# A change to a kernel

A Trainium2 kernel in Tile. Each change is traced through the code before it is run; then its result is given, and at the end why.

## The inputs

From the reference program:

~~~python
D_MODEL = 1024
BATCH = 1
SEQ = 512
DEPTH = 2
DEC_BATCH = 8
DEC_SEQ = 4
PAST_LEN = 4096
PAGE_SIZE = 128
N_MIXERS = 2
N_SSD_LAYERS = (DEPTH + 1) // 2
N_HGRN_LAYERS = DEPTH // 2
SSD_EXPAND = 2
SSD_D_INNER = SSD_EXPAND * D_MODEL
SSD_HEAD_DIM = 64
SSD_N_HEADS = SSD_D_INNER // SSD_HEAD_DIM
SSD_N_GROUPS = 4
SSD_HEADS_PER_GROUP = SSD_N_HEADS // SSD_N_GROUPS
SSD_D_STATE = 128
SSD_CONV_W = 4
SSD_GN = SSD_N_GROUPS * SSD_D_STATE
SSD_CONV_DIM = SSD_D_INNER + 2 * SSD_GN
SSD_IN_DIM = SSD_D_INNER + SSD_CONV_DIM + SSD_N_HEADS
SSD_CHUNK = 64
HGRN_EXPAND = 128
HGRN_N_HEADS = D_MODEL // HGRN_EXPAND
HGRN_DK = HGRN_EXPAND
HGRN_DV = D_MODEL // HGRN_N_HEADS
HGRN_F = HGRN_N_HEADS * HGRN_DK
HGRN_IN_DIM = 2 * HGRN_F + 2 * D_MODEL
HGRN_CHUNK = 32
LB_FLOOR = 1e-20
D_FF = 4 * D_MODEL
EPS = 1e-5
kernel_name = 'hybrid_ssd_hgrn2_decoder_step'
~~~

The reference program's inputs, by name, type and shape:

~~~text
x_prompt: float32 [1, 512, 1024]
x_sample: float32 [8, 4, 1024]
state_ssd_conv: float32 [1, 8, 3, 3072]
state_ssd_ssm: float32 [1, 8, 32, 64, 128]
state_hgrn: float32 [1, 8, 8, 128, 128]
norm_mix_w: float32 [2, 1024]
norm_mlp_w: float32 [2, 1024]
norm_f_w: float32 [1024]
ssd_w_in: float32 [1, 1024, 5152]
ssd_conv_w: float32 [1, 4, 3072]
ssd_conv_b: float32 [1, 3072]
ssd_dt_bias: float32 [1, 32]
ssd_a_log: float32 [1, 32]
ssd_d: float32 [1, 32]
ssd_norm_w: float32 [1, 2048]
ssd_w_out: float32 [1, 2048, 1024]
hgrn_w_in: float32 [1, 1024, 4096]
hgrn_lb_raw: float32 [1, 1024]
hgrn_norm_w: float32 [1, 1024]
hgrn_w_out: float32 [1, 1024, 1024]
mlp_w_up: float32 [2, 1024, 4096]
mlp_w_down: float32 [2, 4096, 1024]
~~~

## The kernel

This version passes the check below. Parts that the changes do not touch are left out, as marked.

~~~python
from contextlib import ExitStack
import numpy as np
import concourse.bass as bass
import concourse.tile as tile
from concourse import mybir
from concourse._compat import with_exitstack
F32 = mybir.dt.float32
F32R = mybir.dt.float32r
I32 = mybir.dt.int32
AF = mybir.ActivationFunctionType
ALU = mybir.AluOpType
ADD, SUB, MUL, MAX, MIN = ALU.add, ALU.subtract, ALU.mult, ALU.max, ALU.min
P = 128
D = 1024
KT = D // P
NP_ = 512
NS = 32
T = NP_ + NS
HF = T // 2
SEQS = 8
EPS = 1e-5
G = 4
def _order(text):
    seen, found = {}, []
    for x in text.split():
        n, x = (int(x[0]), x[1:]) if x[0].isdigit() else (1, x)
        for _ in range(n):
            j = seen.get(x, 0)
            seen[x] = j + 1
            found.append((x[0], int(x[1]), j))
    return found
ORDER = _order("4z0 6i0 6i1 4z1 3i2 o0 i2 o0 i2 o0 i2 o0 2i3 o1 i3 o1 i3 o1 i3 o1 i3 4z2 4z3 4o2 4o3")
PACE = (1.1, 0.9, 1.4, 0.8)
PACE_LEVELS, PACE_STATES = 1.8, 1.6
U_SSD_IN = 0
U_SSD_OUT = U_SSD_IN + 40
U_MLP = U_SSD_OUT + 16
U_HGRN_IN = U_MLP + 64
U_HGRN_OUT = U_HGRN_IN + 32
U_MLP2 = U_HGRN_OUT + 8
N_UNITS = U_MLP2 + 64
SLOTS = (("p1", 0), ("p2", 1), ("n6", 3), ("q7", 4), ("n5", 6), ("p3", 9), ("q4", 12))
MLP_GROUPS = 4
# ... lines 44 to 47 left out
    def slots():
        found = sorted((7 * i + t, name, u) for i, u in enumerate(pairs) for name, t in SLOTS)
        return [x[1:] for x in found]
# ... lines 51 to 66 left out
V_CONVB = 40
V_CONVW = 64
V_D = 160
V_SSDN = 176
V_HGRNN = 192
V_LB = 200
N_VEC = 208
@with_exitstack
def trunk(ctx: ExitStack, tc: tile.TileContext, io):
    nc = tc.nc
    PS = bass.MemoryType.PSUM
    const = ctx.enter_context(tc.tile_pool(name="const", bufs=1))
    pers = ctx.enter_context(tc.tile_pool(name="pers", bufs=1))
    wraw = ctx.enter_context(tc.tile_pool(name="wraw", bufs=3))
    wcv = ctx.enter_context(tc.tile_pool(name="wcv", bufs=4))
    psb = ctx.enter_context(tc.tile_pool(name="psb", bufs=2, space=PS))
    psm = ctx.enter_context(tc.tile_pool(name="psm", bufs=4, space=PS))
    dram = ctx.enter_context(tc.tile_pool(name="dram", bufs=1, space=bass.MemoryType.DRAM))
    xa = pers.tile([P, KT, T], F32, name="x")
    x = [xa[:, k] for k in range(KT)]
    vec = const.tile([P, N_VEC], F32, name="vec")
    ident = const.tile([P, P], F32, name="ident")
    ones = const.tile([P, 2], F32, name="ones")
    nc.vector.memset(ones, 1.0)
    warm = const.tile([P, 2], F32, name="warm")
    nc.scalar.activation(warm, ones, AF.Exp)
    nc.scalar.dma_start(vec, io["vec"])
    first = [wraw.tile([P, 1024], F32, tag="raw", name=f"raw{i}") for i in range(2)]
# ... lines 95 to 99 left out
    ssq = const.tile([P, T], F32, name="ssq")
    nc.gpsimd.memset(ssq, 0.0)
    nt = ctx.enter_context(tc.tile_pool(name="nt", bufs=2))
    cold = psm.tile([P, 512], F32, tag="mx", name="cold")
# ... lines 104 to 133 left out
    def load_next():
        kind, u = loads[state["load"]]
        state["load"] += 1
        if kind == "u":
            raw = wraw.tile([P, 1024], F32, tag="raw", name=f"raw{u}")
            nc.sync.dma_start(raw, io["W"][u])
        elif kind == "a22":
            raw = mp["w"].tile([P, 512], F32, tag="a22", bufs=1, name=f"a22_{u}")
            nc.sync.dma_start(raw, io["W"][u + 1][:, 512:])
        else:
            raw = mp["w"].tile([P, 1024], F32, tag="v", bufs=2, name=f"v{u}")
# ... lines 145 to 151 left out
    def pinned(ins):
        tc.keep_in_program_order(ins)
    def split(raw, hi, lo, eng=None):
        nc.scalar.copy(hi, raw)
        (eng or nc.vector).tensor_tensor(lo, raw, hi.bitcast(F32), SUB)
# ... lines 157 to 159 left out
        (kind, u), at = jobs[state["conv"]]
# ... lines 161 to 186 left out
    def halves(tag, u):
        return [wcv.tile([P, 512], F32R, tag=tag, name=f"{tag}{u}_{a}") for a in range(2)]
    def added(u):
        return 3 < u < U_MLP and u % 3 == 0
    def added_low(u):
        raw = loaded["u", u]
        lo = sp["w"].tile([P, 1024], F32R, tag="wlo", bufs=1, name=f"wlo{u}")
        nc.scalar.activation(lo, raw, AF.Copy, scale=-1.0)
        lows[u] = [lo[:, :512], lo[:, 512:]]
        for a in range(2):
            nc.gpsimd.dma_start(lows[u][a], io["W"][u][:, 512 * a : 512 * a + 512], accum_op=ADD)
    def form(name, u):
        a1 = loaded["u", u]
        v = loaded.get(("v", u))
        if name == "n6":
            s2 = mp["w"].tile([P, 512], F32, tag="s2", bufs=1, name=f"s2_{u}")
# ... lines 203 to 211 left out
        hi = wcv.tile([P, 512], F32R, tag="whi", name=f"fh{u}_{name}")
        lo = wcv.tile([P, 512], F32R, tag="wlo", name=f"fl{u}_{name}")
        split(raw, hi, lo)
        return [hi], [lo]
    def halves_of(job):
        return 2 if job[0][0] == "u" else 1
    def ahead():
        while state["conv"] < len(jobs) and state["live"] + halves_of(jobs[state["conv"]]) <= 4:
            state["live"] += halves_of(jobs[state["conv"]])
            conv_unit()
    def take(key):
        i = place[key]
        if mp:
            ahead()
            assert state["conv"] > i
        else:
            while state["conv"] <= min(i + 1, len(jobs) - 1) and jobs[state["conv"]][0][0] == "u":
                conv_unit()
        return ready.pop(key)
    def unit(u):
        return take(("u", u))
    queues = [[], []]
    def tick():
        for q in queues:
            if q:
                q[0][1] -= 1
                while q and q[0][1] <= 0:
                    step(q)
    def step(q):
        try:
            q[0][1] += next(q[0][0])
        except StopIteration:
            left = q.pop(0)[1]
            if q:
                q[0][1] += left
    def background(gen, name, after=None, q=0, wait=1.0):
        i = len(queues[q])
        if after is not None:
            i = max([k + 1 for k, e in enumerate(queues[q]) if e[2] == after], default=0)
        queues[q].insert(i, [gen, wait if i == 0 else 0.0, name])
    def drain(name):
        for q in queues:
            while any(e[2] == name for e in q):
                step(q)
    def block(w, c):
        return w[c // 512][:, c % 512 : c % 512 + P]
# ... lines 258 to 273 left out
    def acc_tile(name):
        return psb.tile([P, 2, 512], F32, tag="acc", name=name)
    def mx(name):
        return psm.tile([P, 512], F32, tag="mx", name=name)
    def v3(t):
        return t.rearrange("p (a b) -> p a b", a=2)
    def newton(ms, n, at=None):
        p = ms.shape[0]
        if at is None:
            r, t, m = (nt.tile([P, n], F32, tag=f"nw{c}", name=f"nw{c}")[:p] for c in "rtm")
        else:
            r, t, m = at
        nc.vector.tensor_scalar(r.bitcast(I32), ms.bitcast(I32), -0.5, 1597463007.0, MUL, ADD)
        nc.vector.tensor_scalar(m, ms, -0.5, None, MUL)
        for _ in range(3):
            nc.vector.tensor_tensor(t, r, r, MUL)
            nc.vector.tensor_tensor(t, t, m, MUL)
            nc.vector.scalar_tensor_tensor(r, t, 1.5, r, ADD, MUL)
        return r
    def column_sums(ps, parts, n):
        for i, t in enumerate(parts):
            for j in range(4):
                nc.tensor.matmul(
                    ps[32 * j : 32 * j + 32, :n], ones[:, 0:1].to_broadcast([P, 32]), t[:, j * n : (j + 1) * n],
                    start=(i == 0), stop=(i == len(parts) - 1), tile_position=(0, 32 * j),
                )
    def spread(pss, r, n):
        for e in range(2):
            for a in range(2):
                rows = slice(64 * a, 64 * a + 64)
                c = 64 * a + 32 * e
                nc.tensor.matmul(
                    pss[a][:, e * n : (e + 1) * n], ident[rows, c : c + 1].to_broadcast([64, P]), r[rows],
                    start=True, stop=True, tile_position=(64 * a, 0),
                )
    def rstd_steps(scale, name, res, where, wait):
# ... lines 310 to 312 left out
        rb = where.tile([P, T], F32, tag="rb", bufs=1, name=f"{name}_rb")
        r, t, m, ms = (rb[:, i * n : (i + 1) * n] for i in range(4))
# ... lines 315 to 322 left out
    def scaled_split(t, col, hi, lo):
        nc.scalar.activation(hi, t, AF.Copy, scale=col)
        nc.vector.scalar_tensor_tensor(lo, t, col, hi.bitcast(F32), MUL, SUB)
    def add_squares(t, first, name):
        if first:
            nc.scalar.activation(ssq[:, :T], t, AF.Square)
        else:
            sq = nt.tile([P, 571], F32, tag="t", name=name)[:, :T]
            nc.scalar.activation(sq, t, AF.Square)
            nc.vector.tensor_tensor(ssq[:, :T], ssq[:, :T], sq, ADD)
    uops = [None] * KT
    def new_uops(k, name):
        uops[k] = [pers.tile([P, T], F32R, tag=f"u{c}{k}", name=f"u{c}{k}_{name}") for c in "hl"]
        return uops[k]
    def pre_norm(v0):
        def tile_done(k):
            scaled_split(x[k], vec[:, v0 + k : v0 + k + 1], *new_uops(k, v0))
            add_squares(x[k], k == 0, f"sq{v0}_{k}")
        return tile_done
    xw = []
    def weighted(k):
        xw.append(pers.tile([P, T], F32, tag=f"uh{k}", name=f"xw{k}"))
        return xw[k]
    def last_norm(k):
        nc.scalar.activation(weighted(k), x[k], AF.Copy, scale=vec[:, V_NF + k : V_NF + k + 1])
        add_squares(x[k], k == 0, f"sqf_{k}")
    def add_to_x(m, ps, then):
        with tc.high_priority():
            nc.vector.tensor_tensor(v3(x[m]), ps[:, :, :HF], v3(x[m]), ADD)
        if then is not None:
            then(m)
    def ssd(then):
        es = ExitStack()
        cp = es.enter_context(tc.tile_pool(name="s_const", bufs=1, reuse_waits="tile"))
        pool = es.enter_context(tc.tile_pool(name="s_pool", bufs=1, reuse_waits="tile"))
        p2 = es.enter_context(tc.tile_pool(name="s_p2", bufs=2, reuse_waits="tile"))
        sp["w"] = pool
        wdt = pool.tile([P, KT, NS], F32, tag="bt", name="wdt")
        nc.scalar.dma_start(wdt, io["w_dt"])
        cmask = cp.tile([P, P], F32, name="cmask")
        nc.sync.dma_start(cmask, io["cmask"])
        smask = cp.tile([NS, NS], F32, name="smask")
        nc.sync.dma_start(smask, io["smask"])
        cm = cp.tile([P, SEQS * NS + NS], F32, name="cm")
        nc.gpsimd.memset(cm, 0.0)
        seqrow = cp.tile([P, SEQS], F32, name="seqrow")
        nc.sync.dma_start(seqrow, io["seqrow"])
        sel = cp.tile([P, NS], F32, name="sel")
        nc.sync.dma_start(sel, io["sel"])
        csts = {}
        def conv_state(g):
            csts[g] = cst = cp.tile([P, 6, SEQS, 3], F32, tag="cst", bufs=2, name=f"cst{g}")
            for a, b, n in ((0, 4 * g, 4), (4, 16 + g, 1), (5, 20 + g, 1)):
                nc.sync.dma_start(cst[:, a : a + n], io["conv_in"][:, b : b + n])
        conv_state(0)
        vh = cp.tile([P, V_D - V_CONVB], F32, name="vh")
        nc.vector.tensor_scalar(vh, vec[:, V_CONVB:V_D], 0.5, None, MUL)
        nwh = cp.tile([P, 16], F32, name="nwh")
# ... lines 381 to 383 left out
        xh = [pool.tile([P, 4, T], F32R, tag="y", bufs=2, name=f"xh{i}") for i in range(2)]
        xops = []
        for k in range(KT):
            lo = pool if k < 4 else p2
            lo = lo.tile([P, T], F32R, tag=f"yh{k}" if k < 4 else ("BT", "CT")[k % 2], name=f"xl{k}")
# ... lines 389 to 391 left out
        for k in range(KT):
            sq = pool.tile([P, T], F32, tag="st" if k % 2 else "xs", bufs=6 if k % 2 else 5, name=f"sn_sq{k}")
# ... lines 394 to 405 left out
        def conv_tile(u, ct, cst, dst, rep):
# ... lines 407 to 409 left out
            pre = p2.tile([P, 571], F32, tag="pre", name=f"pre{ct}")
# ... lines 411 to 418 left out
            acc_ = pool.tile([P, 571], F32, tag="cacc", name=f"cacc{ct}")
# ... lines 420 to 424 left out
            th_ = nt.tile([P, 571], F32, tag="t", name=f"th{ct}")
# ... lines 426 to 434 left out
        def zs_tile(u, g=0, j=0):
            if g == G - 1 and j < 3:
                if j < 2:
                    return p2.tile([P, T], F32, tag="pre", name=f"zs{u}")
                return pool.tile([P, T], F32, tag="cacc", name=f"zs{u}")
            return pool.tile([P, T], F32, tag="zs", bufs=5, name=f"zs{u}")
        def z_product(u, ops=uops):
            w = unit(u)
            ps = acc_tile(f"ps{u}")
            products(ps, w, ops, True, True)
            return ps
        def silu2(u, zs, z):
            th = nt.tile([P, 571], F32, tag="t", name=f"thz{u}")[:, :T]
            nc.scalar.activation(v3(th), z, AF.Tanh, scale=0.5)
            nc.vector.scalar_tensor_tensor(v3(zs), v3(th), 1.0, z, ADD, MUL)
# ... lines 450 to 475 left out
        def normed():
            for k in range(KT):
                t = pool.tile([P, T], F32, tag="st", bufs=6, name=f"xn{k}")
                nc.vector.scalar_tensor_tensor(t, x[k], vec[:, V_NMIX0 + k : V_NMIX0 + k + 1], rb, MUL, MUL)
                split(t, *new_uops(k, "s"))
                yield 0.8
        rb = None
        def scan(g, BT, CT, xs, par):
# ... lines 484 to 489 left out
            hT = pool.tile([P, 512], F32, tag="hT", name=f"hT{g}")
            def rows(c):
                w = pool.tile([P, 8, P], F32, tag="st", bufs=6, name=f"w{g}_{c}")
                nc.gpsimd.dma_start(w, cum_d[hs, c * P : (c + 1) * P].partition_broadcast(P))
                ws_.append(w)
            def weights(c):
                w = ws_[c]
                if c > 0:
                    E = es_[c] = pool.tile([P, 512], F32, tag="E", bufs=2, name=f"E{g}_{c}").rearrange("p (j t) -> p j t", t=P)
# ... lines 499 to 508 left out
            def tokens(c):
# ... lines 510 to 512 left out
                xd = pool.tile([P, 8, 64], F32, tag="xd", bufs=2, name=f"xd{g}_{c}")
# ... lines 514 to 516 left out
                xt = pool.tile([P, 8, 64], F32, tag="xt", bufs=2, name=f"xt{g}_{c}")
# ... lines 518 to 539 left out
            def before(c):
                cs = slice(c * P, (c + 1) * P)
                E = es_.pop(c)
                pi = mx(f"pi{g}_{c}")
                for j in range(4):
                    nc.tensor.matmul(pi[:, j * P : (j + 1) * P], hT[:, j * P : (j + 1) * P], CT[:, cs], start=True, stop=True)
                nc.vector.tensor_tensor(E, pi.rearrange("p (j t) -> p j t", t=P), E, MUL)
                nc.vector.tensor_tensor(y[:, :, cs], y[:, :, cs], E, ADD)
            def states():
                q = len(sts)
                st = pool.tile([P, 2, 512], F32, tag="st", bufs=6, name=f"st{g}_{q}")
                nc.sync.dma_start(st, io["ssm_in"][g][:, 2 * q : 2 * q + 2])
                sts.append(st)
            def weighted(c):
                nc.vector.tensor_tensor(ws_[c], ws_[c], cb[:, c : c + 1, :].to_broadcast([P, 8, P]), MUL)
# ... lines 555 to 561 left out
            y = yr[g] = pool.tile([P, 4, T], F32, tag="y", bufs=2, name=f"y{g}")
# ... lines 563 to 573 left out
            bt = pool.tile([P, 4, P], F32, tag="bt", name=f"bt{g}")
            with tc.high_priority():
                nc.scalar.copy(bt.rearrange("p a b -> p (a b)"), pbt)
            cb = pool.tile([P, 512], F32, tag="cb", name=f"cb{g}").rearrange("p (a b) -> p a b", b=P)
# ... lines 578 to 613 left out
            xd = pool.tile([P, 8, 64], F32, tag="xd", bufs=2, name=f"xds{g}")
# ... lines 615 to 617 left out
            xt = pool.tile([P, 8, 64], F32, tag="xt", bufs=2, name=f"xts{g}")
# ... lines 619 to 621 left out
            xq = pool.tile([P, 512], F32R, tag="cb", name=f"xq{g}").rearrange("p (h q) -> p h q", q=64)
# ... lines 623 to 630 left out
            bq = pool.tile([P, P], F32R, tag="bq", name=f"bq{g}")
            nc.scalar.copy(bq, pbs[:, :P])
            nc.vector.tensor_tensor(bq[64:], pbs[64:, :P], bq[64:].bitcast(F32), SUB)
            cbs = pool.tile([NS, NS], F32, tag="cbs", name=f"cbs{g}")
            nc.vector.tensor_tensor(cbs, pbs[:NS, P : P + NS], smask, MUL)
            ws = pool.tile([P, 512], F32, tag="E", bufs=2, name=f"ws{g}")[:NS, :256].rearrange("p (h t) -> p h t", t=NS)
# ... lines 637 to 643 left out
            bm = pool.tile([P, SEQS, P], F32R, tag="st", bufs=6, name=f"bm{g}")
# ... lines 645 to 657 left out
            ysc = pool.tile([P, 8, 64], F32, tag="E", bufs=2, name=f"ysc{g}")
# ... lines 659 to 688 left out
        def gated_norm(g, zs, ops):
# ... lines 690 to 700 left out
            yl = pool.tile([P, 4, T], F32R, tag="y", bufs=2, name=f"yl{g}")
            for j in range(4):
                yh = pool.tile([P, T], F32R, tag=f"yh{j}", name=f"yh{g}_{j}")
# ... lines 704 to 709 left out
        def dt_product():
            wd = pool.tile([P, KT, NS], F32, tag="E", bufs=2, name="wd")
# ... lines 712 to 724 left out
            pdx = pool.tile([P, 640], F32, tag="xs", bufs=5, name="pdx")
# ... lines 726 to 730 left out
        def dt_steps(pdx):
            tmp = pool.tile([P, 5, 160], F32, tag="st", bufs=6, name="dt_tmp")
            dcon = pool.tile([P, 448], F32, tag="st", bufs=6, name="dt_const")
# ... lines 734 to 740 left out
            def ch(t):
                return t.rearrange("p (c h) -> p c h", h=NS)
# ... lines 743 to 758 left out
            tok = cp.tile([P, 2, 5, NS], F32, name="tok")
# ... lines 760 to 764 left out
            md = pool.tile([NS, SEQS, NS], F32, tag="st", bufs=6, name="dt_md")
# ... lines 766 to 780 left out
            cumx = pool.tile([NS, T], F32, tag="xs", bufs=5, name="cumx")
            nc.scalar.copy(cumx[:, :NP_], pt[:NS])
            nc.scalar.copy(cumx[:, NP_:], pe[:NS, 256:288])
            cum_d = dram.tile([NS, T], F32, name="cum_d")
            nc.sync.dma_start(cum_d, cumx)
            nc.scalar.copy(tok[:, 1].rearrange("p c h -> p (c h)"), pc[:, :160])
            ttok = cp.tile([P, 5, NS], F32, name="ttok")
            nc.vector.tensor_tensor(ttok, ch(pc[:, 160:320]), tok[:, 1], SUB)
            dec = cp.tile([P, NS, 12], F32, name="dec")
# ... lines 790 to 793 left out
            etok = cp.tile([P, NS], F32, name="etok")
# ... lines 795 to 797 left out
        def input_unit(u, g, j):
            if j == 0 and g < G - 1:
                conv_state(g + 1)
            if j < 4:
                t = pool.tile([P, 640], F32, tag="xs", bufs=5, name=f"xs{g}_{j}")
            else:
                t = p2.tile([P, 640 if j == 4 else T], F32, tag="BC"[j - 4] + "T", name=f"BC{g}_{j}")
            conv_tile(u, (4 * g + j, 16 + g, 20 + g)[max(j - 3, 0)], csts[g][:, j], t, j < 5)
            xbc[g].append(t)
            if j == 5:
                background(scan(g, xbc[g][4], xbc[g][5], xbc[g][:4], par), f"scan{g}")
                both(g)
        def gate_unit(u, g, j):
            zs = zs_tile(u, g, j)
            z = z_product(u)
            with tc.high_priority():
                silu2(u, zs, z[:, :, :HF])
            zss[g].append(zs)
            if j == 3:
                both(g)
        def both(g):
            if len(xbc[g]) == 6 and len(zss[g]) == 4:
                background(gated_norm(g, zss[g], ops[g]), f"gate{g}", f"scan{g}")
        def out_unit(u, g, j):
            if j == 0:
                drain(f"gate{g}")
            w = unit(u)
            for i in range(2):
                ps = acc_tile(f"po{g}_{j}_{i}")
                products(ps, w, ops[g], True, True, i * P, 2 * P)
                add_to_x(2 * j + i, ps, then if g == G - 1 else None)
# ... lines 829 to 841 left out
    def mlp(name, plan, v0, then, last=False):
        es = ExitStack()
        pool = es.enter_context(tc.tile_pool(name=f"{name}_pool", bufs=4, reuse_waits="tile"))
        gp = es.enter_context(tc.tile_pool(name=f"{name}_g", bufs=8, reuse_waits="tile"))
        ws = es.enter_context(ExitStack())
        tp = ws.enter_context(tc.tile_pool(name=f"{name}_t", bufs=8, reuse_waits="tile"))
        mp["w"] = ws.enter_context(tc.tile_pool(name=f"{name}_w", bufs=2, reuse_waits="tile"))
# ... lines 849 to 853 left out
        sums = []
        def operands():
            yield from rstd_steps(1.0 / D, name, res, nt, wait=3)
            yield 3
            for k in range(4):
                n = []
                for j in (k, k + 4):
                    n.append(pool.tile([P, T], F32, tag="a", name=f"{name}_n{j}"))
                    nc.vector.scalar_tensor_tensor(n[-1], x[j], vec[:, v0 + j : v0 + j + 1], res[0], MUL, MUL)
                b11, b12, b21, b22 = n[0][:, :HF], n[0][:, HF:], n[1][:, :HF], n[1][:, HF:]
                bo = [gp.tile([P, HF], F32R, tag=f"b1{c}{k}", bufs=1, name=f"{name}_b1{c}{k}") for c in "hl"]
# ... lines 865 to 867 left out
                bo = [gp.tile([P, T], F32R, tag=f"b2{c}{k}", bufs=1, name=f"{name}_b2{c}{k}") for c in "hl"]
# ... lines 869 to 872 left out
                t12, t34 = (tp.tile([P, T], F32, tag=f"t{c}", name=f"{name}_t{c}{k}") for c in "hl")
# ... lines 874 to 881 left out
        def split_sums():
            for k, t, (n1, n2) in sorted(sums, key=lambda e: e[0]):
                bo = [pers.tile([P, T], F32R, tag=f"u{c}{k}", name=f"{name}_t{c}{k}") for c in "hl"]
                split(t, *bo)
                fops[n1, k % 4] = [t[:, :HF] for t in bo]
                fops[n2, k % 4] = [t[:, HF:] for t in bo]
                yield 0.5
            for i in (4, 6):
                square_forms(first + i, squares[i], squares[i + 1])
                yield 1
        background(operands(), name, wait=3)
        def up(u):
            w = unit(u)
            ps = acc_tile(f"pm{u}")
            products(ps, w, uops, True, True, run=8 if u in by_load else 0)
            return ps
        def g_tiles(u, a):
            nc.scalar.activation(a, a, AF.Square)
            gh = gp.tile([P, T], F32R, tag="gh", name=f"gh{u}")
            gl = gp.tile([P, T], F32R, tag="gl", name=f"gl{u}")
            split(a, gh, gl)
            g[u] = (gh, gl)
        def squared_relu(u, ps):
            a = pool.tile([P, T], F32, tag="a", name=f"a{u}")
            nc.vector.scalar_tensor_tensor(v3(a), ps[:, :, :HF], 0.0, v3(res[0]), MAX, MUL)
            g_tiles(u, a)
            i = u - first
            squares[i] = a
            if i in (1, 3):
                square_forms(u - 1, squares.pop(i - 1), squares.pop(i))
        banks = {}
        squares = {}
        def square_forms(u, a0, a1):
# ... lines 915 to 924 left out
            for i, (t, n1, n2) in enumerate(((a1, "q4", "n6"), (a0, "n5", "q7"))):
                th, tl = (tp.tile([P, T], F32R, tag=f"t{c}", name=f"{name}_g{c}{u}_{i}") for c in "hl")
# ... lines 927 to 929 left out
        def release(n):
            state["live"] -= n
        def seventh(name_, u):
# ... lines 933 to 952 left out
            if keep:
                with tc.high_priority():
                    d[keep] = pool.tile([P, HF], F32, tag=keep, bufs=1 + (keep == "sv"), name=f"{keep}_{u}")
# ... lines 956 to 968 left out
            with tc.high_priority():
                if name_ in ("p1", "n6"):
                    d[name_] = pool.tile([P, T], F32, tag="a", name=f"a{u}_{name_}")
# ... lines 972 to 1030 left out
    def hgrn(then):
        es = ExitStack()
        cp = es.enter_context(tc.tile_pool(name="h_const", bufs=1, reuse_waits="tile"))
        pool = es.enter_context(tc.tile_pool(name="h_pool", bufs=2, reuse_waits="tile"))
        lmask = cp.tile([P, 5, NS], F32, name="lmask")
        nc.sync.dma_start(lmask, io["lmask"])
        bmask = cp.tile([P, 4, NS], F32, name="bmask")
        nc.sync.dma_start(bmask, io["bmask"])
        idm = cp.tile([P, NS], F32, name="idm")
        nc.sync.dma_start(idm, io["sel"])
        slmask = cp.tile([NS, 3, NS], F32, name="slmask")
        nc.sync.dma_start(slmask, io["slmask"])
        seqcol = cp.tile([P, SEQS, NS], F32, name="h_seqcol")
        nc.sync.dma_start(seqcol, io["seqcol"])
        seqrow = cp.tile([P, SEQS], F32, name="h_seqrow")
        nc.sync.dma_start(seqrow, io["seqrow"])
        sel = cp.tile([P, NS], F32, name="h_sel")
        nc.sync.dma_start(sel, io["sel"])
        raw = vec[:, V_LB : V_LB + 8]
        mx_ = cp.tile([P, 8], F32, name="lb_max")
        nc.vector.tensor_tensor(mx_, raw, raw, MAX)
        p = cp.tile([P, 8], F32, name="lb_p")
        nc.vector.tensor_tensor(p, raw, mx_, SUB)
        nc.scalar.activation(p, p, AF.Exp)
        den = cp.tile([P, 8], F32, name="lb_den")
        nc.vector.reciprocal(den, p)
        nc.vector.tensor_tensor(p, p, den, MUL)
        lb = cp.tile([P, 8], F32, name="lb")
        nc.vector.tensor_tensor(lb, p, p, SUB)
        lbf = cp.tile([P, 8], F32, name="lbf")
        nc.vector.tensor_scalar(lbf, lb, 1e-20, None, MAX)
        olb = cp.tile([P, 8], F32, name="olb")
        nc.vector.tensor_scalar(olb, lb, -1.0, 1.0, MUL, ADD)
        res = []
        background(rstd_steps(1.0 / D, "hn", res, nt, wait=3), "hn", wait=3)
        def product(u):
            w = unit(u)
            ps = acc_tile(f"ps{u}")
            products(ps, w, uops, True, True)
            return ps
        def project(u, name, ps=None):
            ps = product(u) if ps is None else ps
            t = pool.tile([P, T], F32, tag="ev", bufs=3, name=f"{name}{u}")
            nc.vector.tensor_tensor(v3(t), ps[:, :, :HF], v3(res[0]), MUL)
            return t
        def levels(h, QQ, K, f, d):
            q, Q = QQ[:, 0], QQ[:, 1]
            ac = pool.tile([P, 4, NS], F32, tag="ac", name=f"ac{h}")
            att = pool.tile([P, 4, P], F32, tag="att", name=f"att{h}")
            sats = pool.tile([NS, 3, NS], F32, tag="sats", name=f"sats{h}")
            Tt = f
            s = 1
            lev = 0
            while s < P:
# ... lines 1085 to 1106 left out
                else:
# ... lines 1108 to 1114 left out
                    for b in range(0, P, 2 * s):
                        nc.scalar.copy(att[b : b + s, :, b + s : b + 2 * s], pa[b : b + s, : 4 * s].rearrange("p (c i) -> p c i", i=s))
                w = T if s <= 2 else NP_
                n = w // (2 * s)
                tv = Tt[:, : 2 * n].rearrange("p (b e) -> p b e", e=2)
                qv = Q[:, :w].rearrange("p (b e t) -> p b e t", e=2, t=s)
                kv = K[:, :w].rearrange("p (b e t) -> p b e t", e=2, t=s)
                nc.vector.tensor_tensor(qv[:, :, 1], qv[:, :, 1], tv[:, :, 0:1].to_broadcast([P, n, s]), MUL)
                nc.vector.tensor_tensor(kv[:, :, 0], kv[:, :, 0], tv[:, :, 1:2].to_broadcast([P, n, s]), MUL)
                Tn = pool.tile([P, n], F32, tag=f"T{s}", name=f"T{h}_{s}")
                nc.vector.tensor_tensor(Tn.unsqueeze(2), tv[:, :, 0:1], tv[:, :, 1:2], MUL)
                if s == 16:
                    nc.vector.tensor_tensor(
                        att.rearrange("p c (b i) -> p c b i", i=NS), ac.unsqueeze(2).to_broadcast([P, 4, 4, NS]),
                        bmask.unsqueeze(1).to_broadcast([P, 4, 4, NS]), MUL,
                    )
                if s == 2:
                    d["Ts"] = Tn[:, NP_ // 4 : T // 4]
                    nc.gpsimd.tensor_copy(
                        K[:, T:640].rearrange("p (a b) -> p a b", b=NS), K[:, sc].unsqueeze(1).to_broadcast([P, 3, NS])
                    )
                    nc.vector.tensor_tensor(sats[:, 0], sats[:, 0], sats[:, 1], ADD)
                    nc.vector.tensor_tensor(sats[:, 0], sats[:, 0], sats[:, 2], ADD)
                Tt = Tn
                s *= 2
                yield PACE_LEVELS
                if s == 16 and h < 7 or s == 8 and h == 7:
                    assert "vz" in d
                    values(h, d)
                    yield PACE_LEVELS
            d.update(Tt=Tt, att=att, sats=sats, QQ=QQ, K=K)
            background(states(h, d), f"hs{h}", q=1)
        def values(h, d):
            vz = d["vz"]
            pv = mx(f"pv{h}")
            for c in range(4):
                cs = slice(c * P, (c + 1) * P)
                nc.tensor.transpose(pv[:, cs], vz[:, cs], ident)
            vt = pool.tile([P, 4, P], F32, tag="vt", name=f"vt{h}")
            nc.scalar.copy(vt.rearrange("p a b -> p (a b)"), pv)
            vr = pool.tile([P, P], F32, tag="vr", name=f"vr{h}")
            nc.gpsimd.tensor_copy(
                vr.rearrange("p (a b) -> p a b", b=NS), vz[:, NP_:T].unsqueeze(1).to_broadcast([P, 4, NS])
            )
            pvs = mx(f"pvs{h}")
            nc.tensor.transpose(pvs[:, :P], vr, ident)
            vs = pool.tile([P, P], F32, tag="vs", name=f"vs{h}")
            nc.scalar.copy(vs, pvs[:, :P])
            vq = pool.tile([P, P], F32, tag="vq", name=f"vq{h}")
            vh_ = pool.tile([P, P], F32R, tag="vh", name=f"vh{h}")
            nc.scalar.copy(vh_, vs)
            nc.scalar.copy(vq, vh_.bitcast(F32))
            for r in (32, 96):
                rs = slice(r, r + 32)
                nc.vector.tensor_tensor(vq[rs], vs[rs], vq[rs], SUB)
            d.update(vt=vt, vs=vs, vq=vq)
        def states(h, d):
            vt, vs, vq, Tt, Ts, att, sats, K = (d[i] for i in ("vt", "vs", "vq", "Tt", "Ts", "att", "sats", "K"))
            Q = d["QQ"][:, 1]
            st = pool.tile([P, SEQS, P], F32, tag="hst", name=f"hst{h}")
            nc.sync.dma_start(st, io["hgrn_in"][h])
            pk = mx(f"pk{h}")
            for c in range(4):
                cs = slice(c * P, (c + 1) * P)
                nc.tensor.transpose(pk[:, cs], K[:, cs], ident)
            kt = pool.tile([P, 4, P], F32, tag="kt", name=f"kt{h}")
            nc.scalar.copy(kt.rearrange("p a b -> p (a b)"), pk)
            qm = pool.tile([P, SEQS, NS], F32, tag="qm", name=f"qm{h}")
            nc.vector.tensor_tensor(qm, Q[:, sc].unsqueeze(1).to_broadcast([P, SEQS, NS]), seqcol, MUL)
            vm = pool.tile([P, SEQS, P], F32R, tag="vm", bufs=1, name=f"vm{h}")
            nc.vector.tensor_tensor(
                vm, vq.unsqueeze(1).to_broadcast([P, SEQS, P]), seqrow.unsqueeze(2).to_broadcast([P, SEQS, P]), MUL
            )
            yield PACE_STATES
            pS = mx(f"pS{h}")
            for c in range(4):
                nc.tensor.matmul(pS[:, c * P : (c + 1) * P], kt[:, c], vt[:, c], start=True, stop=True)
            S = pool.tile([P, 4, P], F32, tag="S", name=f"S{h}")
            nc.scalar.copy(S[:, 0], pS[:, :P])
            for c in range(1, 4):
                nc.vector.scalar_tensor_tensor(S[:, c], S[:, c - 1], Tt[:, c : c + 1], pS[:, c * P : (c + 1) * P], MUL, ADD)
            nc.sync.dma_start(io["hgrn_p"][h], S[:, 3])
            yield 0.5 * PACE_STATES
            pz = mx(f"pz{h}")
            for s in range(SEQS):
                c = s % 4
                nc.tensor.matmul(
                    pz[32 * c : 32 * c + 32, :P], qm[:, s], st[:, s], start=(s < 4), stop=(s >= 4), tile_position=(0, 32 * c)
                )
            nc.tensor.transpose(pz[:, P : 2 * P], K[:, NP_:], ident)
            zi = pool.tile([P, P], F32, tag="zi", name=f"zi{h}")
            nc.scalar.copy(zi, pz[:, :P])
            kq = pool.tile([P, P], F32R, tag="kq", name=f"kq{h}")
            nc.scalar.copy(kq, pz[:, P : 2 * P])
            nc.vector.tensor_tensor(kq[64:], pz[64:, P : 2 * P], kq[64:].bitcast(F32), SUB)
            yield 0.5 * PACE_STATES
            po = mx(f"po{h}")
            for c in range(4):
                cs = slice(c * P, (c + 1) * P)
                nc.tensor.matmul(po[:, cs], att[:, c], vt[:, c], start=True, stop=(c == 0))
                if c > 0:
                    nc.tensor.matmul(po[:, cs], Q[:, cs], S[:, c - 1], start=False, stop=True)
            pzs = mx(f"pzs{h}")
            nc.tensor.matmul(pzs[:NS, :P], sel, zi, start=True, stop=False)
            nc.tensor.matmul(pzs[:NS, :P], sats[:, 0], vs[:NS], start=False, stop=True)
            o2 = pool.tile([P, 5, P], F32, tag="o2", name=f"o2{h}")
            nc.gpsimd.memset(o2[:, 4], 0.0)
            nc.scalar.activation(o2[:, :4].rearrange("p a b -> p (a b)"), po, AF.Square)
            nc.scalar.activation(o2[:NS, 4], pzs[:NS, :P], AF.Square)
            ms = pool.tile([P, 5], F32, tag="oms", name=f"oms{h}")
            nc.vector.tensor_reduce(ms, o2, mybir.AxisListType.X, ADD)
            nc.vector.tensor_scalar(ms, ms, 1.0 / P, EPS, MUL, ADD)
            r = newton(ms, 5)
            nc.vector.tensor_tensor(
                o2[:, :4], po.rearrange("p (a b) -> p a b", b=P), r[:, :4].unsqueeze(2).to_broadcast([P, 4, P]), MUL
            )
            nc.vector.tensor_scalar(o2[:NS, 4], pzs[:NS, :P], r[:NS, 4:5], None, MUL)
            yield PACE_STATES
            for i in range(2):
                pn = mx(f"pn{h}_{i}")
                nc.tensor.matmul(pn, kq, vm[:, 4 * i : 4 * i + 4].rearrange("p s v -> p (s v)"), start=True, stop=True)
                for j in range(4):
                    s = 4 * i + j
                    nc.vector.scalar_tensor_tensor(st[:, s], st[:, s], Ts[:, s : s + 1], pn[:, j * P : (j + 1) * P], MUL, ADD)
                yield PACE_STATES
            nc.sync.dma_start(io["hgrn_s"][h], st)
            yield PACE_STATES
            pt = mx(f"pt{h}")
            pts = mx(f"pts{h}")
            for c in range(4):
                nc.tensor.transpose(pt[:, c * P : (c + 1) * P], o2[:, c], ident)
            nc.tensor.transpose(pts[:, :NS], o2[:NS, 4], ident[:NS, :NS])
            g = d["g"]
# ... lines 1248 to 1252 left out
        def head(u, h):
# ... lines 1254 to 1259 left out
            QQ = pool.tile([P, 2, T], F32, tag="q", name=f"q{h}")
            q, Q = QQ[:, 0], QQ[:, 1]
            nc.scalar.activation(q, qz, AF.Sigmoid)
            nc.vector.tensor_tensor(q, qz, q, MUL)
            fz = project(u + 1, "fz", pf)
            f = pool.tile([P, T], F32, tag="f", name=f"f{h}")
            K = pool.tile([P, 640], F32, tag="K", name=f"K{h}")
            nf = pool.tile([P, T], F32, tag="nf", name=f"nf{h}")
            nc.scalar.activation(f, fz, AF.Sigmoid)
            nc.scalar.activation(nf, fz, AF.Sigmoid, scale=-1.0)
            nc.vector.scalar_tensor_tensor(f, nf, lbf[:, hc], f, MUL, ADD)
            nc.vector.tensor_scalar(K[:, :T], nf, olb[:, hc], None, MUL)
            nc.vector.tensor_tensor(Q, q, f, MUL)
            d = {}
            background(levels(h, QQ, K, f, d), f"hl{h}", wait=2.5)
            d["vz"] = project(u + 2, "vz")
            gz = project(u + 3, "gz")
            g = pool.tile([P, T], F32, tag="g", name=f"g{h}")
# ... lines 1278 to 1280 left out
        sc = slice(NP_, T)
        u = U_HGRN_IN
        ops = [[pool.tile([P, T], F32R, tag=f"o{c}{h}", bufs=1, name=f"o{c}{h}") for c in "hl"] for h in range(8)]
# ... lines 1284 to 1297 left out
    def finish(w, ops, pss):
        es = ExitStack()
        pool = es.enter_context(tc.tile_pool(name="f_pool", bufs=2, reuse_waits="tile"))
        ms2 = (KT - 2, KT - 1)
        for h in range(2):
            hs = slice(h * HF, (h + 1) * HF)
            sqs = []
            for m, (hi, lo), ps in zip(ms2, w, pss):
# ... lines 1306 to 1310 left out
                sq = pool.tile([P, HF], F32, tag=f"sq{m}", name=f"sq{m}_{h}")
# ... lines 1312 to 1322 left out
            rb = pool.tile([P, HF], F32, tag="rb", name=f"fn_rb{h}")
# ... lines 1324 to 1332 left out
            y = pool.tile([P, KT, HF], F32, tag="y", name=f"y{h}")
# ... lines 1334 to 1346 left out
_OUT = {
# ... lines 1348 to 1354 left out
def _constants():
# ... lines 1356 to 1360 left out
    same = (j[:, None] // 4) == (j[None, :] // 4)
# ... lines 1362 to 1367 left out
    c["seqs"] = np.ascontiguousarray(np.concatenate([np.tile(c["smask"], (1, 4)), np.tile(same.astype(np.float32), (1, 4))], axis=1))
# ... lines 1369 to 1373 left out
    c["lmask"] = np.ascontiguousarray(np.tile(lv, (4, 1, 1)))
# ... lines 1375 to 1384 left out
    def up(w):
        return w.reshape(KT, P, -1, P).transpose(2, 1, 0, 3).reshape(-1, P, 1024)
    def out4(w):
        return w.reshape(4, P, 4, 256).transpose(2, 1, 0, 3).reshape(4, P, 1024)
    def down(w):
        return w.reshape(KT, P, KT, P).transpose(2, 1, 0, 3).reshape(8, P, 1024)
# ... lines 1391 to 1402 left out
    def mlp(l, last):
        w1, w2 = up(f["mlp_w_up"][l]), f["mlp_w_down"][l]
        ts = []
        for q in range(MLP_GROUPS):
            d = down(w2[1024 * q : 1024 * (q + 1)]).copy()
            ms = slice(2, KT - 2 if last and q == MLP_GROUPS - 1 else KT)
            d[ms] = d[ms].reshape(-1, P, KT // 2, 2, P).transpose(0, 1, 3, 2, 4).reshape(-1, P, 1024)
            ts += [w1[8 * q : 8 * q + 8], d]
        return ts
# ... lines 1412 to 1419 left out
    def cols(v):
        return v.reshape(-1, P).T
# ... lines 1422 to 1440 left out
def _build(arrays):
    import concourse.bacc as bacc
    nc = bacc.Bacc("TRN2", target_bir_lowering=False, num_devices=1)
    io = {n: nc.dram_tensor(f"in_{n}", v.shape, mybir.dt.from_np(v.dtype), kind="ExternalInput").ap() for n, v in arrays.items()}
    for n, s in _OUT.items():
        io[n] = nc.dram_tensor(f"out_{n}", s, F32, kind="ExternalOutput").ap()
    with tile.TileContext(nc) as tc:
        trunk(tc, io)
    return nc
# ... lines 1450 to 1469 left out
~~~

## The check

Each version is built for the chip and then run in the instruction-level simulator with its race detector on. The run must end, and the outputs must be finite and agree with the reference within bounds. A version can fail by a data race, a semaphore race, a deadlock, NaN or inf, wrong values, a read of memory that it has not written, or a refusal by the build. The simulator fills memory that was never written with NaN and refuses most reads of bytes that still belong to an earlier tile. Tile gives a tile its slot at its first write; tiles of one tag take their slots in the order in which the code first writes them, while other ready work may be reordered; a deadlock over slots is found when the kernel is built.

## Change 1, to the kernel above

~~~diff
--- before.py
+++ after.py
@@ -1,3 +1,4 @@
+import dataclasses
 from contextlib import ExitStack
 import numpy as np
 import concourse.bass as bass
@@ -1034,16 +1035,16 @@
         pool = es.enter_context(tc.tile_pool(name="h_pool", bufs=2, reuse_waits="tile"))
         lmask = cp.tile([P, 5, NS], F32, name="lmask")
         nc.sync.dma_start(lmask, io["lmask"])
-        bmask = cp.tile([P, 4, NS], F32, name="bmask")
-        nc.sync.dma_start(bmask, io["bmask"])
         idm = cp.tile([P, NS], F32, name="idm")
         nc.sync.dma_start(idm, io["sel"])
         slmask = cp.tile([NS, 3, NS], F32, name="slmask")
         nc.sync.dma_start(slmask, io["slmask"])
-        seqcol = cp.tile([P, SEQS, NS], F32, name="h_seqcol")
-        nc.sync.dma_start(seqcol, io["seqcol"])
-        seqrow = cp.tile([P, SEQS], F32, name="h_seqrow")
-        nc.sync.dma_start(seqrow, io["seqrow"])
+        qm = cp.tile([P, SEQS * NS], F32, name="h_qm")
+        nc.gpsimd.memset(qm, 0.0)
+        km = cp.tile([P, SEQS * NS], F32, name="h_km")
+        nc.gpsimd.memset(km, 0.0)
+        att = cp.tile([P, 4, P], F32, name="h_att")
+        nc.gpsimd.memset(att, 0.0)
         sel = cp.tile([P, NS], F32, name="h_sel")
         nc.sync.dma_start(sel, io["sel"])
         raw = vec[:, V_LB : V_LB + 8]
@@ -1059,6 +1060,8 @@
         nc.vector.tensor_tensor(lb, p, p, SUB)
         lbf = cp.tile([P, 8], F32, name="lbf")
         nc.vector.tensor_scalar(lbf, lb, 1e-20, None, MAX)
+        mhalf = cp.tile([P, 5], F32, name="h_half")
+        nc.gpsimd.memset(mhalf, -0.5)
         olb = cp.tile([P, 8], F32, name="olb")
         nc.vector.tensor_scalar(olb, lb, -1.0, 1.0, MUL, ADD)
         res = []
@@ -1073,10 +1076,11 @@
             t = pool.tile([P, T], F32, tag="ev", bufs=3, name=f"{name}{u}")
             nc.vector.tensor_tensor(v3(t), ps[:, :, :HF], v3(res[0]), MUL)
             return t
+        def steps(ap, *dims):
+            return dataclasses.replace(ap, ap=(ap.ap[0], *dims))
         def levels(h, QQ, K, f, d):
             q, Q = QQ[:, 0], QQ[:, 1]
             ac = pool.tile([P, 4, NS], F32, tag="ac", name=f"ac{h}")
-            att = pool.tile([P, 4, P], F32, tag="att", name=f"att{h}")
             sats = pool.tile([NS, 3, NS], F32, tag="sats", name=f"sats{h}")
             Tt = f
             s = 1
@@ -1117,22 +1121,16 @@
                 w = T if s <= 2 else NP_
                 n = w // (2 * s)
                 tv = Tt[:, : 2 * n].rearrange("p (b e) -> p b e", e=2)
-                qv = Q[:, :w].rearrange("p (b e t) -> p b e t", e=2, t=s)
-                kv = K[:, :w].rearrange("p (b e t) -> p b e t", e=2, t=s)
-                nc.vector.tensor_tensor(qv[:, :, 1], qv[:, :, 1], tv[:, :, 0:1].to_broadcast([P, n, s]), MUL)
-                nc.vector.tensor_tensor(kv[:, :, 0], kv[:, :, 0], tv[:, :, 1:2].to_broadcast([P, n, s]), MUL)
+                both = steps(Q[:, s : s + 1], (T - s, 2), (2 * s, n), (1, s))
+                nc.vector.tensor_tensor(both, both, steps(Tt[:, :1], (1, 2), (2, n), (0, s)), MUL)
                 Tn = pool.tile([P, n], F32, tag=f"T{s}", name=f"T{h}_{s}")
                 nc.vector.tensor_tensor(Tn.unsqueeze(2), tv[:, :, 0:1], tv[:, :, 1:2], MUL)
                 if s == 16:
-                    nc.vector.tensor_tensor(
-                        att.rearrange("p c (b i) -> p c b i", i=NS), ac.unsqueeze(2).to_broadcast([P, 4, 4, NS]),
-                        bmask.unsqueeze(1).to_broadcast([P, 4, 4, NS]), MUL,
-                    )
+                    for b in range(0, P, NS):
+                        nc.scalar.copy(att[b : b + NS, :, b : b + NS], ac[b : b + NS])
                 if s == 2:
                     d["Ts"] = Tn[:, NP_ // 4 : T // 4]
-                    nc.gpsimd.tensor_copy(
-                        K[:, T:640].rearrange("p (a b) -> p a b", b=NS), K[:, sc].unsqueeze(1).to_broadcast([P, 3, NS])
-                    )
+                    nc.gpsimd.tensor_copy(steps(km[:, :1], (36, SEQS), (1, 4)), steps(K[:, NP_ : NP_ + 1], (4, SEQS), (1, 4)))
                     nc.vector.tensor_tensor(sats[:, 0], sats[:, 0], sats[:, 1], ADD)
                     nc.vector.tensor_tensor(sats[:, 0], sats[:, 0], sats[:, 2], ADD)
                 Tt = Tn
@@ -1142,7 +1140,7 @@
                     assert "vz" in d
                     values(h, d)
                     yield PACE_LEVELS
-            d.update(Tt=Tt, att=att, sats=sats, QQ=QQ, K=K)
+            d.update(Tt=Tt, sats=sats, QQ=QQ, K=K)
             background(states(h, d), f"hs{h}", q=1)
         def values(h, d):
             vz = d["vz"]
@@ -1160,16 +1158,9 @@
             nc.tensor.transpose(pvs[:, :P], vr, ident)
             vs = pool.tile([P, P], F32, tag="vs", name=f"vs{h}")
             nc.scalar.copy(vs, pvs[:, :P])
-            vq = pool.tile([P, P], F32, tag="vq", name=f"vq{h}")
-            vh_ = pool.tile([P, P], F32R, tag="vh", name=f"vh{h}")
-            nc.scalar.copy(vh_, vs)
-            nc.scalar.copy(vq, vh_.bitcast(F32))
-            for r in (32, 96):
-                rs = slice(r, r + 32)
-                nc.vector.tensor_tensor(vq[rs], vs[rs], vq[rs], SUB)
-            d.update(vt=vt, vs=vs, vq=vq)
+            d.update(vt=vt, vs=vs)
         def states(h, d):
-            vt, vs, vq, Tt, Ts, att, sats, K = (d[i] for i in ("vt", "vs", "vq", "Tt", "Ts", "att", "sats", "K"))
+            vt, vs, Tt, Ts, sats, K = (d[i] for i in ("vt", "vs", "Tt", "Ts", "sats", "K"))
             Q = d["QQ"][:, 1]
             st = pool.tile([P, SEQS, P], F32, tag="hst", name=f"hst{h}")
             nc.sync.dma_start(st, io["hgrn_in"][h])
@@ -1179,12 +1170,7 @@
                 nc.tensor.transpose(pk[:, cs], K[:, cs], ident)
             kt = pool.tile([P, 4, P], F32, tag="kt", name=f"kt{h}")
             nc.scalar.copy(kt.rearrange("p a b -> p (a b)"), pk)
-            qm = pool.tile([P, SEQS, NS], F32, tag="qm", name=f"qm{h}")
-            nc.vector.tensor_tensor(qm, Q[:, sc].unsqueeze(1).to_broadcast([P, SEQS, NS]), seqcol, MUL)
-            vm = pool.tile([P, SEQS, P], F32R, tag="vm", bufs=1, name=f"vm{h}")
-            nc.vector.tensor_tensor(
-                vm, vq.unsqueeze(1).to_broadcast([P, SEQS, P]), seqrow.unsqueeze(2).to_broadcast([P, SEQS, P]), MUL
-            )
+            nc.vector.tensor_copy(steps(qm[:, :1], (36, SEQS), (1, 4)), steps(Q[:, NP_ : NP_ + 1], (4, SEQS), (1, 4)))
             yield PACE_STATES
             pS = mx(f"pS{h}")
             for c in range(4):
@@ -1199,14 +1185,14 @@
             for s in range(SEQS):
                 c = s % 4
                 nc.tensor.matmul(
-                    pz[32 * c : 32 * c + 32, :P], qm[:, s], st[:, s], start=(s < 4), stop=(s >= 4), tile_position=(0, 32 * c)
+                    pz[32 * c : 32 * c + 32, :P], qm[:, s * NS : (s + 1) * NS], st[:, s], start=(s < 4), stop=(s >= 4), tile_position=(0, 32 * c)
                 )
-            nc.tensor.transpose(pz[:, P : 2 * P], K[:, NP_:], ident)
+            for i in range(2):
+                nc.tensor.transpose(pz[:, (i + 1) * P : (i + 2) * P], km[:, i * P : (i + 1) * P], ident)
             zi = pool.tile([P, P], F32, tag="zi", name=f"zi{h}")
             nc.scalar.copy(zi, pz[:, :P])
-            kq = pool.tile([P, P], F32R, tag="kq", name=f"kq{h}")
-            nc.scalar.copy(kq, pz[:, P : 2 * P])
-            nc.vector.tensor_tensor(kq[64:], pz[64:, P : 2 * P], kq[64:].bitcast(F32), SUB)
+            kq = pool.tile([P, 2 * P], F32, tag="kq", name=f"kq{h}")
+            nc.scalar.copy(kq, pz[:, P : 3 * P])
             yield 0.5 * PACE_STATES
             po = mx(f"po{h}")
             for c in range(4):
@@ -1219,23 +1205,31 @@
             nc.tensor.matmul(pzs[:NS, :P], sats[:, 0], vs[:NS], start=False, stop=True)
             o2 = pool.tile([P, 5, P], F32, tag="o2", name=f"o2{h}")
             nc.gpsimd.memset(o2[:, 4], 0.0)
-            nc.scalar.activation(o2[:, :4].rearrange("p a b -> p (a b)"), po, AF.Square)
-            nc.scalar.activation(o2[:NS, 4], pzs[:NS, :P], AF.Square)
             ms = pool.tile([P, 5], F32, tag="oms", name=f"oms{h}")
-            nc.vector.tensor_reduce(ms, o2, mybir.AxisListType.X, ADD)
-            nc.vector.tensor_scalar(ms, ms, 1.0 / P, EPS, MUL, ADD)
-            r = newton(ms, 5)
-            nc.vector.tensor_tensor(
-                o2[:, :4], po.rearrange("p (a b) -> p a b", b=P), r[:, :4].unsqueeze(2).to_broadcast([P, 4, P]), MUL
-            )
-            nc.vector.tensor_scalar(o2[:NS, 4], pzs[:NS, :P], r[:NS, 4:5], None, MUL)
+            nc.gpsimd.memset(ms, 1.0)
+            for c in range(4):
+                nc.scalar.activation(o2[:, c], po[:, c * P : (c + 1) * P], AF.Square, accum_out=ms[:, c : c + 1])
+            nc.scalar.activation(o2[:NS, 4], pzs[:NS, :P], AF.Square, accum_out=ms[:NS, 4:5])
+            nc.gpsimd.tensor_scalar(ms, ms, 1.0 / P, EPS, MUL, ADD)
+            r = pool.tile([P, 5], F32, tag="or", name=f"or{h}")
+            nc.gpsimd.tensor_tensor(r, ms, mhalf, ALU.pow)
             yield PACE_STATES
             for i in range(2):
                 pn = mx(f"pn{h}_{i}")
-                nc.tensor.matmul(pn, kq, vm[:, 4 * i : 4 * i + 4].rearrange("p s v -> p (s v)"), start=True, stop=True)
+                for j in range(4):
+                    rs = slice(32 * j, 32 * j + 32)
+                    nc.tensor.matmul(
+                        pn[:, j * P : (j + 1) * P], kq[rs, i * P : (i + 1) * P], vs[rs], start=True, stop=True,
+                        tile_position=(32 * j, 0),
+                    )
                 for j in range(4):
                     s = 4 * i + j
                     nc.vector.scalar_tensor_tensor(st[:, s], st[:, s], Ts[:, s : s + 1], pn[:, j * P : (j + 1) * P], MUL, ADD)
+                if i == 0:
+                    nc.vector.tensor_tensor(
+                        o2[:, :4], po.rearrange("p (a b) -> p a b", b=P), r[:, :4].unsqueeze(2).to_broadcast([P, 4, P]), MUL
+                    )
+                    nc.vector.tensor_scalar(o2[:NS, 4], pzs[:NS, :P], r[:NS, 4:5], None, MUL)
                 yield PACE_STATES
             nc.sync.dma_start(io["hgrn_s"][h], st)
             yield PACE_STATES
@@ -1257,18 +1251,18 @@
                 pq, pf = product(u), product(u + 1)
                 drain("hn")
             qz = project(u, "qz", pq)
-            QQ = pool.tile([P, 2, T], F32, tag="q", name=f"q{h}")
+            qk = pool.tile([P, 3, T], F32, tag="q", name=f"q{h}")
+            QQ, K = qk[:, :2], qk[:, 2]
             q, Q = QQ[:, 0], QQ[:, 1]
             nc.scalar.activation(q, qz, AF.Sigmoid)
             nc.vector.tensor_tensor(q, qz, q, MUL)
             fz = project(u + 1, "fz", pf)
             f = pool.tile([P, T], F32, tag="f", name=f"f{h}")
-            K = pool.tile([P, 640], F32, tag="K", name=f"K{h}")
             nf = pool.tile([P, T], F32, tag="nf", name=f"nf{h}")
             nc.scalar.activation(f, fz, AF.Sigmoid)
+            nc.scalar.activation(f, f, AF.Identity, scale=olb[:, hc], bias=lbf[:, hc])
             nc.scalar.activation(nf, fz, AF.Sigmoid, scale=-1.0)
-            nc.vector.scalar_tensor_tensor(f, nf, lbf[:, hc], f, MUL, ADD)
-            nc.vector.tensor_scalar(K[:, :T], nf, olb[:, hc], None, MUL)
+            nc.scalar.activation(K, nf, AF.Copy, scale=olb[:, hc])
             nc.vector.tensor_tensor(Q, q, f, MUL)
             d = {}
             background(levels(h, QQ, K, f, d), f"hl{h}", wait=2.5)
~~~

### Trace

1. Hunks in order.
 - Import of `dataclasses`.
 - `bmask`, `seqcol` and `seqrow` go. Single `cp` tiles `qm` and `km` ([128, 256]) and `att` ([128, 4, 128]) come, zeroed on GpSimd.
 - `mhalf` [128, 5] of -0.5.
 - `steps` rebuilds an access pattern, and the per-head `att` goes.
 - The two level multiplies become one over Q and K. The `bmask` product becomes four ScalarE copies. The K replication becomes a copy into `km`.
 - `vq`, `vh_` and `vm` go, and `qm` gets a diagonal copy.
 - `pz` takes two transposes of `km`, and `kq` becomes F32 [128, 256].
 - The mean square uses `accum_out`, and the root uses `pow` on GpSimd.
 - `pn` becomes four 32-row matmuls, and the normalisation of `po` moves behind the first update.
 - `qk` [128, 3, 544] holds q, Q and K. `f` is formed by Identity and `K` by Copy.

2. Does the merged multiply touch the right bytes? In `qk`, Q starts at 544 and K at 1088. `steps(Q[:, s : s + 1], (T - s, 2), (2 * s, n), (1, s))` starts at Q+s, and its second plane starts at Q+s+(544-s) = K+0.
 For s=1, n=272: Q takes 1, 3, ..., 543 and K takes 0, 2, ..., 542. For s=16, n=16: Q takes 16..31 and so on up to 511, K takes 0..15 up to 495. For s=64, n=4: Q ends at 64+384+63 = 511.
 The factor `(1, 2), (2, n), (0, s)` gives `tv[...,0]` to Q and `tv[...,1]` to K, as before. There are three free dims on SBUF and the partition step is kept, so the pattern is legal. Input and output are identical elements, so this is an ordinary in-place operation.

3. Is K's lost tail still read? The old `K[:, NP_:]` transpose is replaced, and `pk` reads columns below 512. The printed lines need no column past 543. Parts of `levels`, `states` and `head` are left out.

4. Diagonal placement: `(36, SEQS), (1, 4)` writes column 36s+t, which is 32s + 4s + t. For s=0 it is 0..3, for s=3 it is 108..111, for s=7 it is 252..255. The source `(4, SEQS), (1, 4)` from 512 ends at 543. All other cells stay zero from the memset, so `qm[:, s * NS : (s + 1) * NS]` equals the former masked block.
 Transposing `km[:, 0:128]` puts sequence j's four tokens in rows 32j..32j+31, and `km[:, 128:256]` does that for sequences 4..7.

5. `pz` columns: z uses 0..127 and the transposes use 128..383, inside 512. The z matmuls are a start and a later accumulation per column tile (s=0 with s=4, and so on), all issued before the transposes, so a clear by a transpose comes after the sums are complete. `kq` copies exactly 128..383.

6. `att` blocks: at s=16, b=0, 32, 64, 96 each copy `ac[b:b+32]` ([32, 4, 32]) to the diagonal block. Start partitions match on both sides. Levels 32 and 64 write only `att[b : b + s, :, b + s : b + 2 * s]`. The lower part remains zero. The block product of the old mask is reproduced if `bmask` is the block diagonal, whose definition is left out.

7. Can sharing `att` and `km` over heads mix data? Dependencies follow the order in which the code issues instructions. `levels` of head h+1 runs in queue 0 and `states` of head h in queue 1. If head h+1 is already queued when head h ends, its s=1 step runs at once and its s=2 step, which writes `km`, follows about 1.8 ticks later.
 `states(h)` starts with wait 1.0 if queue 1 is empty and reaches the `km` transposes after 1.6 + 0.8 more. Then the overwrite would be issued first, giving wrong numbers. If head h+1 is queued later, the read is first. The number of ticks per unit lies in `products`, which is left out, so this stays possible and not shown. `att` has more room: five waits of 1.8 precede its first write at s=16, against 3.2 from the first step of `states` to its read.

8. Gate arithmetic. Old f = sig + lbf·(1-sig). New f = olb·sig + lbf, and olb = 1-lb, so they agree. `K` = olb·nf is the same. Both scales and the bias are [128, 1] operands, legal on ScalarE.

9. Norm: `ms` is set to 1.0, then columns 0..3 are accumulated on all rows and column 4 on rows 0..31. The other rows of column 4 stay finite. `(ms / 128 + EPS) ** -0.5` is positive under the root. All GpSimd operands are SBUF, so the PSUM ban is respected. `o2` is written by Square and later overwritten by the product, in order under Tile's tracking.

10. Does holding `po` longer lock the four `mx` slots? With `pv` and `pvs` of another head issued in between, `pn{h}_0` can be the fourth tile after `po`. The release of `po` hangs on the multiply by `r`, which does not use `pn`. It can become ready by itself, so no cycle is visible here.

11. The new update matmuls. For i=0: j=0 reads rows 0..31 at `tile_position=(0, 0)` and writes `pn[:, 0:128]`. j=1 reads rows 32..63 at (32, 0) and writes `pn[:, 128:256]`. j=2 is at (64, 0), columns 256..383, and j=3 at (96, 0), columns 384..511. i=1 repeats this with `kq` columns 128..255. Values are right: row group j holds sequence 4i+j's keys, and `vs[rs]` holds the replicated values.

12. Which banks do these four writes use? `mx` gives one [128, 512] F32 tile, 2048 bytes per partition, that is one bank. All four outputs span all 128 partitions of it. So four different row tiles write every quadrant of one bank, with 128 columns each.
 Do the disjoint columns or the issue order make that safe? The Trainium skill's page "PSUM — Partial Sum Buffer" says different row tiles must not access one bank at the same time, that software has to order them, and that such a pair raises a collision error from 4 columns up. The page "TensorE: Matmul & The Clock Gate" says matmuls on distinct row groups run concurrently, starting about 4 ns apart, so queue order gives no separation.

13. Is there any wait between them? The loop body holds only `nc.tensor.matmul`. The first reader, `scalar_tensor_tensor(st[:, s], ...)`, comes after all four. They are matmuls on one engine, and Tile adds no wait between matmuls of two row tiles that write one tile.
 The unchanged `spread` differs exactly here: row tiles (0, 0) and (64, 0) write `pss[0]` and `pss[1]`, two banks. In `pz` the tiles share a bank but are column tiles (0, 32c) on different quadrants, which may coincide.

14. Weighing. The arithmetic of the level multiply, gate, norm and state update holds. The `km` overwrite between heads depends on a pace not printed. The row-tile writes into one bank occur in every head, twice, on every schedule, starting with head 0 and before any output comparison. The forecast is a PSUM bank conflict at `pn{h}_0`, reported by the race detector, with wrong values from `km` as the second possibility.

Verdict before the run: it fails with a data race (chance of passing: 17 in 100).

### Result

The version failed with a data race.

~~~text
PsumBankConflict: PSUM bank conflict (core 0): PE WRITE(pn0_0_11424) and the earlier PE WRITE(pn0_0_11424) both use PSUM bank 7, partitions 0-31, and nothing orders them: the earlier instruction is PE instruction #6523 and engine PE is only synchronized with PE instructions through #6473. PSUM collision: two Tensor Engine matmuls from different row tiles (stationary operands at SBUF partitions 0 and 32, tiling mode 32x128) write the same PSUM bank quadrant (partitions 0-127 and 0-127) without ordering. The PE array runs different row tiles of one tiling mode concurrently; on trn2 this is NRT error 1004 (PSUM_COLLISION) at 4 or more fp32 columns per matmul and silently wrong sums at 1-2 columns.
Prior Instruction I-11425 :  PE Matmult wait:S[Activation_49]>=1090 out=[dt.float32@pn0_0_11424_set:[[512, 128], [1, 128]]] in=[dt.float32@vs0_11049_set:[[128, 32], [1, 128]], dt.float32@kq0_11341_set:[[256, 32], [1, 128]]] start_tensor_calc=True stop_tensor_calc=True tile_size=(32, 128) tile_position=(0, 0) 
Current Instruction I-11426 :  PE Matmult out=[dt.float32@pn0_0_11424_set+128:[[512, 128], [1, 128]]] in=[dt.float32@vs0_11049_set+4096:[[128, 32], [1, 128]], dt.float32@kq0_11341_set+8192:[[256, 32], [1, 128]]] start_tensor_calc=True stop_tensor_calc=True tile_size=(32, 128) tile_position=(32, 0) 
  Fi
~~~

## Trying a fix

Steps 11 to 13 hold: I-11425 and I-11426 are `pn0_0`'s matmuls from row tiles 0 and 32, both in bank 7. Each row tile needs its own bank. Step 7's possible early `km` overwrite is mended too, by filling it in `states`. The message's end is cut.

~~~diff
--- before.py
+++ after.py
@@ -1131,5 +1131,4 @@
                 if s == 2:
                     d["Ts"] = Tn[:, NP_ // 4 : T // 4]
-                    nc.gpsimd.tensor_copy(steps(km[:, :1], (36, SEQS), (1, 4)), steps(K[:, NP_ : NP_ + 1], (4, SEQS), (1, 4)))
                     nc.vector.tensor_tensor(sats[:, 0], sats[:, 0], sats[:, 1], ADD)
                     nc.vector.tensor_tensor(sats[:, 0], sats[:, 0], sats[:, 2], ADD)
@@ -1172,4 +1171,5 @@
             nc.scalar.copy(kt.rearrange("p a b -> p (a b)"), pk)
             nc.vector.tensor_copy(steps(qm[:, :1], (36, SEQS), (1, 4)), steps(Q[:, NP_ : NP_ + 1], (4, SEQS), (1, 4)))
+            nc.gpsimd.tensor_copy(steps(km[:, :1], (36, SEQS), (1, 4)), steps(K[:, NP_ : NP_ + 1], (4, SEQS), (1, 4)))
             yield PACE_STATES
             pS = mx(f"pS{h}")
@@ -1216,14 +1216,15 @@
             yield PACE_STATES
             for i in range(2):
-                pn = mx(f"pn{h}_{i}")
-                for j in range(4):
+                for j in (2 * i, 2 * i + 1):
+                    pn = mx(f"pn{h}_{j}")
                     rs = slice(32 * j, 32 * j + 32)
-                    nc.tensor.matmul(
-                        pn[:, j * P : (j + 1) * P], kq[rs, i * P : (i + 1) * P], vs[rs], start=True, stop=True,
-                        tile_position=(32 * j, 0),
-                    )
-                for j in range(4):
-                    s = 4 * i + j
-                    nc.vector.scalar_tensor_tensor(st[:, s], st[:, s], Ts[:, s : s + 1], pn[:, j * P : (j + 1) * P], MUL, ADD)
+                    for e in range(2):
+                        nc.tensor.matmul(
+                            pn[:, e * P : (e + 1) * P], kq[rs, e * P : (e + 1) * P], vs[rs], start=True, stop=True,
+                            tile_position=(32 * j, 0),
+                        )
+                    for e in range(2):
+                        s = 4 * e + j
+                        nc.vector.scalar_tensor_tensor(st[:, s], st[:, s], Ts[:, s : s + 1], pn[:, e * P : (e + 1) * P], MUL, ADD)
                 if i == 0:
                     nc.vector.tensor_tensor(
~~~

Each `pn` bank now receives only one row tile, for sequences j and 4+j. A reused slot waits for its readers. The K tail is final after s=2, so the later `km` copy keeps its values. Four `pn` tiles replace two, beside live `po` and `pzs`; the four slots suffice because each `pn` is freed by its own updates. Remaining risks are a slot deadlock, shared `att`, and values from `accum_out` or `pow` that the collision hid. Chance of passing: 77 in 100.

The patched version passed the check.

The run confirms that one bank per row tile removes the conflict, and that the four `pn` tiles cause no slot deadlock; the patched version was not run on a chip. The patch cures the fault and keeps the 32-row products, at the price of four `mx` tiles a head for two. "Each row tile needs its own bank" is too strong: a wait would also do. The `km` hunk was never tested alone; `att` is still shared over heads.

## Why change 1 failed

The rule is in the message and in the Trainium skill's page "PSUM — Partial Sum Buffer": different row tiles may not use one bank at the same time, and software must order them.

Before the change, one full-height `nc.tensor.matmul(pn, kq, vm[:, 4 * i : 4 * i + 4]...)` wrote each bank, and the masked `vm` kept the sequences apart, so no row tiles met in `pn`.

A chip would be harmed: the PSUM page reports the collision error measured for such writes at 4 or more fp32 columns; here each writes 128. The kernel itself was not run on a chip.

The trace in hindsight. Steps 12 and 13 decided it. The doubt of steps 7 and 14 over `km` rests on the ticks in `products` and on when the next head is queued, and those lines are left out. No run settles that doubt: the first stopped at `pn0_0`, in head 0, and the patched version fills `km` in `states`, next to `qm`. Its pass shows that the shared `att` and `qm` held there. It also bears out, for the simulator, the merged multiply, the diagonal placement, the gate, the `pow` norm and the late read of `po`. Steps 3 and 6 leaned on left-out lines, and the pass agrees with both.

To carry over. When one matmul is split into several at different row positions of the array, check that row tiles whose outputs share a 32-partition quadrant write different PSUM banks, or that a wait separates them; disjoint columns and queue order do not make it safe.
